# A change to a kernel

A Trainium2 kernel in raw Bass. Each change is traced through the code before it is run; then its result is given, and at the end why.

## The inputs

From the reference program:

~~~python
D_MODEL = 1024
BATCH = 1
SEQ = 512
DEPTH = 1
NSA_HEADS = 8
NSA_KV_HEADS = 2
NSA_HEAD_DIM = 64
NSA_GROUP = NSA_HEADS // NSA_KV_HEADS
NSA_WIDTH = NSA_HEADS * NSA_HEAD_DIM
CMP_BLOCK = 32
CMP_STRIDE = 16
SLC_BLOCK = 64
SLC_TOPK = 16
WINDOW = 512
Q_BLOCK = 128
FORCE_SCORE = 1e4
NEG_INF = -1e30
RWKV_HEADS = 8
RWKV_HEAD_DIM = 64
RWKV_WIDTH = RWKV_HEADS * RWKV_HEAD_DIM
DECAY_RANK = 64
ICLR_RANK = 64
VRES_RANK = 32
GATE_RANK = 128
LNX_EPS = 1e-5 * RWKV_HEAD_DIM
D_FF = 2816
CONV_WIDTH = 3
EPS = 1e-6
NSA_Q_COLS = NSA_WIDTH
NSA_KV_COLS = NSA_KV_HEADS * NSA_HEAD_DIM
NSA_GATE_COLS = NSA_HEADS * 3
RWKV_SPLITS = (RWKV_WIDTH, RWKV_WIDTH, RWKV_WIDTH, DECAY_RANK, ICLR_RANK, GATE_RANK)
RWKV_COLS = sum(RWKV_SPLITS)
MERGE_COLS = 2 * D_MODEL
IN_SPLITS = (NSA_Q_COLS, NSA_KV_COLS, NSA_KV_COLS, NSA_KV_COLS, NSA_KV_COLS, NSA_KV_COLS, NSA_KV_COLS, NSA_GATE_COLS, RWKV_COLS, MERGE_COLS)
IN_COLS = sum(IN_SPLITS)
DEPTH_2 = 2
N_MIXERS = 4
N_MOD = 9
def setup_inputs(seed=0):
    out = dict(first_inputs(seed))
    for name, value in second_inputs(seed + 1).items():
        if name != "x":
            out[name + "_2"] = value
    return out
def setup_inputs(seed=0):
    import zlib
    import numpy as np
    out = dict(_drawn_inputs(seed))
    spreads = {}
    factors = {'qk_gain': 5.349,
     'cmp_pe': 4.624,
     'rwkv_k_k': 5.445,
     'rwkv_ln_b': 8.0,
     'diff_lambda_2': 3.183,
     'diff_subln_g_2': 3.251}
    for name, (base, spread) in spreads.items():
        noise = np.random.default_rng([zlib.crc32(name.encode()), seed]).standard_normal(out[name].shape)
        drawn = base * np.exp(spread * noise) if base else spread * noise
        out[name] = __import__('jax').numpy.asarray(drawn.astype(out[name].dtype))
    for name, factor in factors.items():
        out[name] = (out[name] * factor).astype(out[name].dtype)
    return out
~~~

## The kernel

This version passes the check below. Parts that the changes do not touch are left out, as marked.

~~~python
from contextlib import ExitStack
import numpy as np
import concourse.bass as bass
from concourse import mybir
F32 = mybir.dt.float32
F32R = mybir.dt.float32r
I32 = mybir.dt.int32
ALU = mybir.AluOpType
ACT = mybir.ActivationFunctionType
AX = mybir.AxisListType
P = 128
S = 512
TT = S // P
D = 1024
KD = D // P
# ... lines 16 to 25 left out
DIFF_HEADS = 8
NEG = -1e30
DECAY = float(np.exp(-0.5))
NSA_HEADS, NSA_GROUPS = 8, 2
CMP_BLOCK, CMP_STRIDE = 32, 16
NC = (S - CMP_BLOCK) // CMP_STRIDE + 1
CHUNK = 64
NCH = S // CHUNK
RW_TILES = [0, 4, 1, 12, 13, 2, 3, 5, 6, 7, 8, 9, 10, 11]
Z_FIRST = 3
NS_UNITS = [4, 5, 6, 8, 0, 1, 2, 3, None, 7, 9]
PAIRS = 4
LNX_EPS = 1e-5 * HD
LAM_INIT = 0.8 - 0.6 * float(np.exp(-0.3))
VEC = {}
_at = 0
for _name, _n in [("norm_mix", 8), ("norm_ffn", 8), ("final_g", 8), ("pool_scale", 8), ("subln", 1),
                  ("norm_g", 48), ("conv", 132), ("mod_b", 144), ("mu", 14), ("w0", 4), ("a0", 4), ("k_k", 4),
                  ("k_a", 4), ("r_k", 4), ("ln_w", 4), ("ln_b", 4), ("qk_gain", 4)]:
    VEC[_name] = (_at, _n)
    _at += _n
NVEC = _at
CST = {}
_at = 0
for _name, _n in [("ident", 128), ("means", 128), ("pair", 128)]:
    CST[_name] = (_at, _at + _n)
    _at += _n
NCST = _at
RW_PE_HEAD = ["kss", "w", "a", "krs", "g", "tokA", "tokV", "tokB", "P1a", "P1b", "bonus", "tokK"]
RW_PE_REST = (["P2a", "+w", "+a", "P2b", "X0a", "X0b", "XSa", "XSb", "A1a", "A1b", "+kss", "X1a", "Y1a", "X1b", "Y1b",
               "A2a", "A2b", "+krs", "X2a", "Y2a", "X2b", "Y2b", "A3a", "A3b", "X3a", "Y3a", "X3b", "Y3b",
               "A4a", "A4b", "+g", "X4a", "Y4a", "X4b", "Y4b", "A5a", "A5b", "+bonus", "Y5a", "Y5b", "MV", "W", "WT", "U0", "AT"]
              + [f"s{c}" for c in range(NCH - 1)]
              + ["u", "+tokA", "y", "mean", "+tokB", "+tokV", "+P1a", "+P1b", "vss", "+tokK", "vrs"])
RW_ACT_HEAD = ["kkq", "kstd", "sw", "a", "Ep", "En", "Em", "D", "g", "tokA", "tokV", "tokB", "tokK"]
RW_ACT_REST = ["+sw", "+a", "+kkq", "X0a", "X0b", "X1a", "T1a", "X1b", "T1b", "+kstd", "X2a", "T2a", "X2b", "T2b",
               "+Ep", "+En", "X3a", "T3a", "X3b", "T3b", "+Em", "+D", "X4a", "T4a", "X4b", "T4b", "+g", "T5a", "T5b",
               "MV", "U0", "AT", "U", "y", "+tokA", "+tokB", "+tokV", "ysq", "vstd", "+tokK"]
RW_DVE_HEAD = ["kk0", "kmax", "krec", "krexp", "kkn", "cs", "rel", "dsum", "relm", "a1", "kh", "A", "B", "R", "rk", "K",
               "eye", "P1a", "P1b", "bonus"]
RW_DVE_REST = (["XT0", "+kk0", "P2a", "P2b", "+cs", "+rel", "+dsum", "L1a", "L1b",
                "+relm", "+kmax", "+krec", "+krexp", "L2a", "L2b", "+kkn", "+a1", "+kh", "L3a", "L3b",
                "+A", "+B", "L4a", "L4b", "+rk", "L5a", "L5b", "+bonus", "W", "WT"]
               + [f"S{c}" for c in range(NCH - 1)]
               + ["+eye", "yc", "+P1a", "+P1b", "vrec", "vrexp", "yn", "yb", "o"])
RW_POOL_HEAD = ["kka", "DD"]
RW_POOL_REST = ["+kka", "+K", "+R", "+DD"]
def pair_steps(head, rest):
    steps = [(x, 0) for x in head]
    for p in range(PAIRS):
        steps += [(x[1:], p + 1) if x[0] == "+" else (x, p) for x in rest if x[0] != "+" or p + 1 < PAIRS]
    return steps
# ... lines 78 to 86 stand in the diff
           "q3", "kcn", "n5", "recq", "rexp0", "rexp1", "vs", "n0", "n1", "rexp2", "rexp3", "vw", "n2", "n3",
           "add0", "add1", "max0", "sub0", "add2", "add3", "max1", "sub1"]
          + [f"{x}{j}" for j in range(2) for x in ("sum", "rec", "coef", "mask", "p")])
def upto(steps, name):
    return steps.index(name) + 1
def by_token(x):
    return x.rearrange("p (t n) -> p t n", t=TT)
ROOTS = ((0, 5), (5, 8))
SQUARE_AT = {4 * h + 12: h for h in range(6)}
SUM_AT = {4 * h + 13: h for h in range(6)}
VAR_AT = {4 * h + 14: h for h in range(5)}
HALF = S // 2
ROUNDS = [(0, 4), (4, 3), (7, 3)]
LAST = KF // 2 - 1
FFN_NORM = {2: 4, 3: 5, 4: 7}
def plan_groups():
    order = []
    for p0, n in ROUNDS:
        for p in range(max(p0, 1), p0 + n + 1):
            order += [x for x in [("g", p), ("u", p)] if x not in order and x != ("u", p0 + n)]
        if p0 + n == LAST:
            order.append(("u", LAST))
        order += [("d", (p0, n, dp)) for dp in range(KD // 2)]
    return order
GROUPS = plan_groups()
NG = len(GROUPS)
def group_kp(G):
    kind, at = GROUPS[G]
    return at[1] if kind == "d" else KD // 2
def last_before(G):
    return max([x for x in range(G) if GROUPS[x][0] == "d" and GROUPS[x][1][2] == GROUPS[G][1][2]], default=None)
DOWNS = [G for G in range(NG) if GROUPS[G][0] == "d"]
ROWS = {n: [GROUPS[G][1] for G in DOWNS if GROUPS[G][1][1] == n] for n in (4, 3)}
def slot_user(p):
    return max([G for G in DOWNS if GROUPS[G][1][0] <= p - 4 < GROUPS[G][1][0] + GROUPS[G][1][1]], default=None)
def in_turn(first, late, last):
    steps = []
    for G in range(NG):
        steps += [(x, G - 1) if x in late else (x, G) for x in first if x not in late or G]
    return steps + [(x, NG - 1) for x in last]
ST_PE = in_turn(["P1", "P5", "P3", "P6", "P4", "P2", "P7"], ("P3", "P4"), ["P3", "P4"])
ST_SPLIT = in_turn(["a", "s2", "q", "s4", "b"], ("q", "s4"), ["q", "s4"])
N_PE, N_SPLIT = len(ST_PE), len(ST_SPLIT)
PART_OF = {"P1": "a", "P5": "a", "P3": "s4", "P6": "s2", "P4": "q", "P2": "b", "P7": "b"}
DIFS = [0, 2, 1, 3]
UPS = [G for G in range(NG) if GROUPS[G][0] != "d"]
SNAPS = [(x, G) for G in UPS for x in ("s1", "s5", "s6")]
HIDS = [(x, p) for p in range(LAST) for x in "AB"] + [("plain", LAST)]
SILUS = [(x, p) for p in range(1, KF // 2) for x in ("22", "12", "21")]
PT_STEP = S - P
PT_N = PT_STEP * (TT - 1) + S
class Segment:
    def __init__(self, name, first, tile, shapes, tiles):
        self.name, self.first, self.tile, self.shapes, self.tiles = name, first, tile, shapes, tiles
def plan_stream():
# ... lines 142 to 148 left out
    segments, unit, tile = {}, 0, 0
    for name, shapes, tiles in order:
        segments[name] = Segment(name, unit, tile, shapes, tiles)
        unit, tile = unit + len(shapes), tile + tiles
# ... lines 153 to 155 left out
def plan_loads(segments):
    place, of = {}, []
    for s in segments.values():
        for n in range(fronts(s)):
            place[s.first + n] = len(of)
            of.append(s.first + n)
        if s.name.startswith("ffn"):
            f = int(s.name[3:])
            for G in range(NG):
                for e in range(2):
                    place[f, G, e] = len(of)
                    of.append((f, G, e))
        for n in range(fronts(s), len(s.shapes)):
            place[s.first + n] = len(of)
            of.append(s.first + n)
    return place, of
def build(nc, A, out):
    first_block = second_block = True
    seg = plan_stream()
    place, load_of = plan_loads(seg)
    units = [(s, n) for s in seg.values() for n in range(len(s.shapes))]
    with ExitStack() as ctx:
# ... lines 178 to 213 left out
        ident, means = cst[:, 0:128], cst[:, 128:256]
# ... lines 215 to 217 left out
        psum = ctx.enter_context(nc.psum_tensor("psum", [P, 8, S], F32))
# ... lines 219 to 282 left out
        if first_block:
            ns_in, ns2_in, rw_in = sem("ns_in"), sem("ns2_in"), sem("rw_in")
            ns_pe, ns_act, ns_dve = sem("ns_pe"), sem("ns_act"), sem("ns_dve")
# ... lines 286 to 313 left out
        if first_block:
# ... lines 315 to 319 left out
            (kx, k_n, Pc, q_n, w2_c, cadd, cmul, gl, raw_n, tri, gate_t, kcd, hid_c, cpe, stat_n, kc_n, cb, zraw, kd, Pn, turned_n,
             v_nt, rec_n, nmax_n, esum_n, coef_n, cmx, csum, gq) = mixer_phase(
                ("kx", [P, 2, CMP_BLOCK, 32], F32), ("k_n", [P, 2, S], F32), ("Pc", [P, TT, NSA_HEADS, 32], F32),
                ("q_n", [P, 4, S], F32), ("w2_c", [P, 2, P], F32), ("cadd", [P, TT, NC], F32), ("cmul", [P, TT, NC], F32),
                ("gl", [24, S], F32), ("raw_n", [P, 2, S], F32), ("tri", [P, P], F32), ("gate_t", [P, TT, 24], F32),
# ... lines 325 to 332 left out
            w1_c = turned_n[:].rearrange("p (k l n) -> p k l n", k=2, l=CMP_BLOCK)
# ... lines 334 to 411 left out
        def bank(c):
            return psum[:, c % 4, :]
# ... lines 414 to 457 left out
        def raw_part(f, name, G):
            n = group_kp(G) * P
            if name in ("a", "b"):
                return stage[:, place[f, G, "ab".index(name)] % NSTAGE, 0:2 * n]
# ... lines 462 to 517 left out
        def _(sp):
# ... lines 519 to 522 left out
            def load(c, i=0):
                c, i = fixed(c, i)
                kt, cols = shape_of(c)
                at = place[c]
# ... lines 527 to 531 left out
            def load_group(f, G):
                n, w = group_kp(G) * P, group_source(f, G)
                for e in range(2):
                    q = place[f, G, e]
# ... lines 536 to 546 left out
            for s in seg.values():
                if s.name == "mix_in":
# ... lines 549 to 553 left out
                    for dst, src in ((w1_c, "cmp_w1"), (w2_c[:], "cmp_w2"), (cpe[:], "cmp_pe"), (tri[:], "tri"),
                                     (cadd[:], "cadd"), (cmul[:], "cmul")):
                        if dst is w1_c:
# ... lines 557 to 561 left out
                    sp.wait_ge(ns_pe, upto(NS_PE, "vw"))
# ... lines 563 to 593 left out
        def _(pool):
# ... lines 595 to 675 left out
            def sum_s1(f, G):
                n, q = group_kp(G) * P, place[f, G, 0]
# ... lines 678 to 680 left out
            def sum_s3(f, G):
                n, q = group_kp(G) * P, place[f, G, 1]
# ... lines 683 to 720 left out
        def _(act):
            def hi(c, i=0):
# ... lines 723 to 726 left out
                at = place[c]
# ... lines 728 to 733 left out
                act.activation(w_hi[:, c % 2, 0:kt * cols], stage[:, at % NSTAGE, 0:kt * cols],
                               ACT.Copy).then_inc(hi_done, 1)
# ... lines 736 to 759 left out
            def round_h(n_norm, shift, also={}):
                for k in range(KD):
# ... lines 762 to 765 left out
                    if k % 2 and n_norm in FFN_NORM.values():
# ... lines 767 to 769 left out
                        act.activation(h_hi[:, k], hsum[:, k], ACT.Copy).then_inc(hhi_done, 1)
                        act.activation(hsum[:, k - 1], turn_t[(k - 1) % 4], ACT.Identity, bias=shift(k - 1)).then_inc(st_full, 1)
                        full[0] += 1
                    elif k % 2 and n_norm > 1:
# ... lines 774 to 776 left out
                        act.activation(h_hi[:, k], turn_t[k % 4], ACT.Copy).then_inc(hhi_done, 1)
                    else:
                        act.activation(h_hi[:, k], turn_t[k % 4], ACT.Identity, bias=shift(k)).then_inc(hhi_done, 1)
            def up(f):
                s, pairs = seg[f"up{f}"], PAIR[f]
                def body(i):
                    for q in range(2):
# ... lines 784 to 788 left out
                        else:
                            act.wait_ge(unit_done, s.first + 4 * i + 2 * q + 1)
                            act.activation(s_buf[:, q], bank(s.tile + 2 * q), ACT.Silu).then_inc(silu_done, 1)
                        hi(s.first + 2 * q + 3, i)
                        act.wait_ge(hid_done, p + 1)
                        act.activation(hid_hi[:, bass.ds(2 * i + q, 1), :].rearrange("p a n -> p (a n)"), hid[:, q],
                                       ACT.Copy).then_inc(hidhi_done, 1)
# ... lines 796 to 805 left out
            def ffn(f, n_norm):
                s = seg[f"ffn{f}"]
                c = s.first
                def part_hi(name, G):
                    if name in ("a", "b"):
                        q = place[f, G, "ab".index(name)]
# ... lines 812 to 830 left out
                    act.activation(w_part(0, name, group_kp(G)), raw_part(f, name, G), ACT.Copy).then_inc(st_hi, 1)
                def snap(name, G):
# ... lines 833 to 841 left out
                    act.activation(dst, gamma(G) if name == "s5" else beta(G), ACT.Copy).then_inc(st_snap, 1)
# ... lines 843 to 854 left out
                def hid_high(name, p):
# ... lines 856 to 865 left out
                    act.activation(slot_of[:, part].rearrange("p q n -> p (q n)"),
                                   hraw[:, part].rearrange("p q n -> p (q n)"), ACT.Copy).then_inc(st_hhi, 1)
                def dif_high(d):
# ... lines 869 to 874 left out
                    act.activation(dst, src, ACT.Copy).then_inc(st_dhi, 1)
# ... lines 876 to 879 left out
                act.activation(norm_t[:].rearrange("p a n -> p (a n)")[:, 0:S], bank(s.tile), ACT.Silu).then_inc(st_plain, 1)
# ... lines 881 to 884 left out
                act.activation(norm_t[:].rearrange("p a n -> p (a n)")[:, S:2 * S], bank(s.tile + 2), ACT.Silu).then_inc(st_plain, 1)
# ... lines 886 to 917 left out
                            hid_high(x, p)
                    part_hi("s4", G)
                    if G + 1 < NG:
                        part_hi("b", G + 1)
                    else:
                        hi(c + 5)
                warm(ACT.Sqrt)
                for n in range(KD):
                    if n in (0, 2):
                        hi(c + 6 + n // 2)
                    square(n_norm + 1, n)
                hi(c + 8)
                hi(c + 9)
            def mixed_out(name, n_norm, tiles=range(KD)):
                s = seg[name]
                for n in tiles:
                    if n == 0:
                        warm(ACT.Sqrt)
                    hi(s.first + n + 2)
                    square(n_norm, n)
            act.wait_ge(filled, 2)
            warm(ACT.Sqrt)
            for t in range(TT):
                act.wait_ge(x_in[t], 16)
                if t >= 2:
                    act.wait_ge(sq_done, 2 * t - 2)
                junk = (norm_t[:] if t % 2 else rexp[:].rearrange("p a t n -> p a (t n)")).rearrange("p a n -> p (a n)")
                act.activation(junk, x_tok[:, t], ACT.Square, accum_out=ostd[:, t:t + 1]).then_inc(sq_done, 2)
            def plain(name):
                return lambda k: v(name, k)
            if first_block:
                zero_shift = lambda k: zero[:, 0:1]
                root(0)
                hi(0)
                hi(1)
                act.wait_ge(tables, 16)
                round_h(0, zero_shift)
                s = seg["mix_in"]
                if second_block:
                    act.wait_ge(cond_in, 32)
                    act.activation(c_act[:], c_act[:], ACT.Silu).then_inc(c_done, 1)
                def ns(name, ins):
                    assert NS_ACT[ns_count[0]] == name, (name, NS_ACT[ns_count[0]])
                    ns_count[0] += 1
                    ins.then_inc(ns_act, 1)
                def after_ns(sem_, steps, name):
                    act.wait_ge(sem_, upto(steps, name))
                ns_count = [0]
                def square_n_of(n, src, name):
                    at = {4: 0, 5: 1, 0: 2, 1: 3, 2: 4, 3: 5}[n]
                    after_ns(ns_dve, NS_DVE, name)
                    if at >= 2:
# ... lines 970 to 975 stand in the diff
                    ns(f"h{c}", act.activation(hid_c[:, c, 0:NC], psum[:, 4 + c, 0:NC], ACT.Silu, bias=cb[:, c:c + 1]))
                def doubled(kind):
                    for g in range(NSA_GROUPS):
                        for half in range(2):
                            src = k_n[HD * g:HD * g + HD, kind]
                            ns(f"kd{4 * kind + 2 * g + half}",
                               act.activation(kd[HD * half:HD * half + HD, kind, g], src, ACT.Copy))
                hi(s.first + 2)
                hi(s.first + 3)
                if second_block:
                    act.wait_ge(lam_done, 2)
                    act.activation(lam_exp[:], lam_sum[:], ACT.Exp).then_inc(c_done, 1)
                hi(s.first + 4)
                square_n_of(4, k_n[:, 0], "ks")
                hi(s.first + 5)
                square_n_of(5, k_n[:, 1], "kw")
                compressed(0)
                hi(s.first + 6)
                square_n_of(0, q_n[:, 0], "q0")
                compressed(1)
                after_ns(ns_pe, NS_PE, "ss5")
                ns("stdk", act.activation(stat_n[:, 4:6].rearrange("p a t c -> p (a t c)"), psum[:, 6, 0:16], ACT.Sqrt,
                                          bias=eps[:, 0:1], scale=1.0 / HD))
                hi(s.first + 7)
                square_n_of(1, q_n[:, 1], "q1")
                after_ns(ns_dve, NS_DVE, "kc")
                ns("kcsq", act.activation(raw_n[:, 0, 0:NC], kc_n[:, 0:NC], ACT.Square))
                hi(s.first + 8)
                after_ns(ns_pe, NS_PE, "kcss")
                ns("kcstd", act.activation(stat_n[0:NC, 6, 0, :], psum[0:NC, 4, 0:2], ACT.Sqrt, bias=eps[0:NC, 0:1],
                                           scale=1.0 / HD))
                square_n_of(2, q_n[:, 2], "q2")
                hi(s.first + 9)
                square_n_of(3, q_n[:, 3], "q3")
                hi(s.first + 10)
                after_ns(ns_pe, NS_PE, "ss3")
                ns("stdq", act.activation(stat_n[:, 0:4].rearrange("p a t c -> p (a t c)"), psum[:, 7, 0:32], ACT.Sqrt,
                                          bias=eps[:, 0:1], scale=1.0 / HD))
                after_ns(ns_dve, NS_DVE, "n4")
                doubled(0)
                after_ns(ns_dve, NS_DVE, "kcn")
                for g in range(NSA_GROUPS):
                    for half in range(2):
                        ns(f"kcd{2 * g + half}", act.activation(kcd[HD * half:HD * half + HD, g, 0:NC],
                                                                kc_n[HD * g:HD * g + HD, 0:NC], ACT.Copy))
                act.wait_ge(unit_done, s.first + 9)
                ns("gl", act.activation(gl[:], bank(s.tile + 8)[0:24, :], ACT.Sigmoid))
                hi(s.first + 11)
                after_ns(ns_pe, NS_PE, "gt")
                ns("gt", act.activation(gate_t[:], psum[:, 6, 0:TT * 24].rearrange("p (t n) -> p t n", t=TT), ACT.Copy))
                after_ns(ns_dve, NS_DVE, "n5")
                doubled(1)
                hi(s.first + 12)
                for n, name in enumerate(("vs", "vw")):
                    after_ns(ns_pe, NS_PE, name)
                    ns(name, act.activation(v_nt[:, n], psum[:, 6 + n, :].rearrange("p (t n) -> p t n", t=TT), ACT.Copy))
                def take_z(n, src):
# ... lines 1033 to 1035 left out
                    act.activation(zraw[:, n % 2, 1:S + 1], src, ACT.Copy).then_inc(zraw_done, 1)
                    if n < 13:
                        hi(s.first + 11 + n + 2)
                def exp_c(half):
                    after_ns(ns_dve, NS_DVE, f"sub{half}")
# ... lines 1041 to 1043 left out
                take_z(0, bank(s.tile + 11))
                exp_c(0)
                exp_c(1)
                take_z(1, bank(s.tile + 12))
                take_z(2, bank(s.tile + 13))
# ... lines 1049 to 1059 left out
                def head(p, *names):
# ... lines 1061 to 1063 left out
                    for name in names:
# ... lines 1065 to 1070 left out
                        if name == "g":
                            given(p, "g")
                            rw(p, "g", act.activation(keeps[odd], psum[:, 0, :], ACT.Copy))
# ... lines 1074 to 1090 left out
                        if name[0:3] == "tok":
                            given(p, name)
                            n, b = {"A": (0, 6), "B": (1, 7), "K": (2, 0), "V": (3, 2)}[name[3]]
                            rw(p, name, act.activation(tok[:, n], psum[:, b, :].rearrange("p (c n) -> p c n", c=NCH),
                                                       ACT.Copy))
                M = 4 * NSA_HEADS
                for m in range(M + 2):
                    if m == 2:
                        for half in range(2):
                            after_ns(ns_pe, NS_PE, f"ct{half}")
                            ns(f"ct{half}", act.activation(PTc[:, half], psum[:, 4 + half, :], ACT.Copy))
                    if m >= 2:
# ... lines 1103 to 1106 left out
                        for e in range(2):
                            act.activation(pt_block(G, e, j),
                                           psum[:, 4 + e, 0:(j + 1) * P].rearrange("p (t n) -> p t n", n=P),
                                           ACT.Copy).then_inc(npt_done, 1)
# ... lines 1111 to 1134 left out
                for p in range(PAIRS):
                    head(p + 1, "sw", "a", "kkq")
                    def taken(name, dst, b, n):
                        given(p, ("Y" if name[0] == "T" else "X") + name[1:])
                        rw(p, name, act.activation(heads(dst[:, 4 * n:4 * n + 4]), psum[:, b + n, 0:4 * HD], ACT.Copy))
# ... lines 1140 to 1148 left out
                    rw(p, "MV", act.activation(MV, psum[:, 0, :], ACT.Copy))
                    given(p, "U0")
                    rw(p, "U0", act.activation(U0[:].rearrange("p c d -> p (c d)"), psum[:, 1, :],
                                               ACT.Copy))
                    given(p, "AT")
                    rw(p, "AT", act.activation(AT[:, 1:NCH - 1], psum[:, 4, :].rearrange(
                        "p (c n) -> p c n", c=NCH)[:, 1:NCH - 1], ACT.Copy))
                    given(p, "u")
                    rw(p, "U", act.activation(Ut[:].rearrange("p c d -> p (c d)"), psum[:, 1, :], ACT.Copy))
                    given(p, "y")
                    act.wait_ge(rw_pool, upto(RW_POOL, ("K", min(p + 1, PAIRS - 1))))
                    rw(p, "y", act.activation(tA[:], psum[:, 7, :], ACT.Copy))
# ... lines 1161 to 1168 left out
                for k in range(KD):
                    act.activation(o_hi[:, k], o_nsa[:, k] if k < 4 else zm[:, k - 4], ACT.Copy).then_inc(osplit_hi, 1)
                s = seg["merge"]
                for n in range(KD):
                    for j in range(4):
                        act.wait_ge(unit_done, s.first + 4 * n + j + 1)
                        if j < 2:
                            if n >= 1:
                                act.wait_ge(y_step, 3 * n - (1 if j == 0 else 0))
                            act.activation(sg[:, j], bank(s.tile + 4 * n + j), ACT.Sigmoid).then_inc(sig_done, 1)
                        hi(s.first + 4 * n + j + 2)
                    act.wait_ge(y_step, 3 * n + 3)
                    act.activation(y_hi[:, n], y_t, ACT.Copy).then_inc(yhi_done, 1)
# ... lines 1182 to 1186 left out
            if second_block:
# ... lines 1188 to 1200 left out
                for half in range(2):
                    act.wait_ge(unit_done, s.first + 2 * half + 2)
                    for tt in (0, 2):
                        act.activation(z_tok[:, tt, half * S:half * S + S], psum[:, z_bank(half, tt), :],
                                       ACT.Copy).then_inc(z_act, 1)
# ... lines 1206 to 1221 left out
                def qk_round(m):
                    act.wait_ge(roped, 3 * (m + 1))
                    act.activation(qk_hi[:, m], norm_t[:, m % 2], ACT.Copy).then_inc(qkhi_done, 1)
                def take_v(h):
                    act.wait_ge(post_done, h + 1)
                    act.activation(v_tok[:, :, h * P:(h + 1) * P],
                                   psum[:, 4, :].rearrange("p (t n) -> p t n", t=TT), ACT.Copy).then_inc(vtok_done, 1)
# ... lines 1229 to 1243 left out
                def round_o(h):
                    act.wait_ge(ot_done, h + 1)
                    act.activation(h_hi[:, h], turn_t[h % 4], ACT.Copy).then_inc(ohi_done, 1)
                for m in range(4 * DIFF_HEADS + 3):
                    if m >= 3:
# ... lines 1249 to 1255 left out
                        act.activation(PT[:, h % 2, :, j * P:(j + 1) * P],
                                       psum[:, 4, :].rearrange("p (t n) -> p t n", t=TT),
                                       ACT.Copy).then_inc(pt_done, 1)
# ... lines 1259 to 1279 left out
            for k in range(KD):
                act.wait_ge(xt_done, k + 1)
                act.activation(out_tok[:, :, k * P:(k + 1) * P],
                               psum[:, k % 4, :].rearrange("p (t n) -> p t n", t=TT), ACT.Copy).then_inc(out_copied, 1)
        @block.vector
        def _(dve):
            def lo(c, i=0):
# ... lines 1287 to 1291 left out
                dve.tensor_tensor(w_lo[:, c % 2, 0:kt * cols], stage[:, place[c] % NSTAGE, 0:kt * cols],
# ... lines 1293 to 1349 left out
            def up(f):
                s, pairs = seg[f"up{f}"], PAIR[f]
                def tap(half, c, i):
# ... lines 1353 to 1356 left out
                    src = bank(s.tile + u)
# ... lines 1358 to 1364 left out
                def body(i):
                    for q in range(2):
# ... lines 1367 to 1374 left out
                        dve.tensor_tensor(hid[:, q], s_buf[:, q], taps[:, 1] if f == 0 else bank(s.tile + 2 * q + 1),
# ... lines 1376 to 1393 left out
            def add_to_x(s, n, last_unit, gate):
                dve.wait_ge(unit_done, last_unit + 1)
                dve.scalar_tensor_tensor(out=xT[:, n], in0=bank(s.tile + n), scalar=gate(n), in1=xT[:, n],
# ... lines 1397 to 1408 left out
            def ffn(f, n_norm, layer, which):
# ... lines 1410 to 1416 left out
                def sum_s2(G):
                    n, q = group_kp(G) * P, place[f, G, 0]
# ... lines 1419 to 1424 left out
                def sum_s4(G):
                    n, q = group_kp(G) * P, place[f, G, 1]
# ... lines 1427 to 1510 left out
                def plain_hid(e):
# ... lines 1512 to 1514 left out
                    src = bank(s.tile + 2 * e + 1)
# ... lines 1516 to 1636 left out
            if first_block:
# ... lines 1638 to 1641 left out
                def ns(name, ins):
                    assert NS_DVE[ns_count[0]] == name, (name, NS_DVE[ns_count[0]])
                    ns_count[0] += 1
                    ins.then_inc(ns_dve, 1)
                def given(name):
                    dve.wait_ge(ns_pe, upto(NS_PE, name))
                def done(name):
                    dve.wait_ge(ns_act, upto(NS_ACT, name))
# ... lines 1650 to 1668 left out
                def unit(n):
                    dve.wait_ge(unit_done, s.first + n + 1)
                    return bank(s.tile + n)
                def blocks_of(n, name):
                    cut = unit(n).rearrange("p (b l) -> p l b", l=CMP_STRIDE)
                    dve.tensor_copy(kx[:, n, 0:CMP_STRIDE, 0:NC], cut[:, :, 0:NC])
                    ns(name, dve.tensor_copy(kx[:, n, CMP_STRIDE:CMP_BLOCK, 0:NC], cut[:, :, 1:NC + 1]))
                def kept(n, name, dst):
                    ns(name, dve.tensor_copy(dst, unit(n)))
# ... lines 1678 to 1721 left out
                ns("pe", dve.tensor_copy(kx[:, :, :, NC], cpe[:]))
# ... lines 1723 to 1725 left out
                blocks_of(0, "kx")
# ... lines 1727 to 1756 left out
                given("kc")
                ns("kc", dve.tensor_copy(kc_n[:, 0:NC], psum[:, 4, 0:NC]))
# ... lines 1759 to 1763 left out
                given("vc")
# ... lines 1765 to 1771 left out
                ns("vc", last)
                done("kcstd")
# ... lines 1774 to 1780 left out
                given("kcrs")
# ... lines 1782 to 1790 left out
                kept(9, "vs", raw_n[:, 0])
# ... lines 1792 to 1797 left out
                kept(10, "vw", raw_n[:, 1])
# ... lines 1799 to 2017 left out
                for n in range(KD):
                    for j in range(4):
                        u = s.first + 4 * n + j
                        dve.wait_ge(unit_done, u + 1)
                        if j == 2:
# ... lines 2023 to 2025 left out
                            dve.tensor_tensor(y_t, sg[:, 0], bank(s.tile + 4 * n + 2), ALU.mult).then_inc(y_step, 1)
                        if j == 3:
                            dve.wait_ge(sig_done, 2 * n + 2)
                            dve.tensor_tensor(sg[:, 1], sg[:, 1], bank(s.tile + 4 * n + 3), ALU.mult).then_inc(y_step, 1)
# ... lines 2030 to 2039 left out
            if second_block:
# ... lines 2041 to 2066 left out
                for n in range(KD):
                    dve.wait_ge(pool_y, n + 1)
                    dve.scalar_tensor_tensor(out=xT[:, n], in0=bank(s.tile + n), scalar=gate(0, 1)(n), in1=xT[:, n],
# ... lines 2070 to 2101 left out
                for n in range(2 * KD):
# ... lines 2103 to 2105 left out
                    dve.tensor_copy(raw[:, n % 2], bank(s.tile + n)).then_inc(raw_done, 1)
# ... lines 2107 to 2186 left out
        def _(pe):
            def product(c, i, k_tiles, acts, tile, start, stop):
# ... lines 2189 to 2193 left out
                dst = bank(tile)[0:cols, :]
# ... lines 2195 to 2199 left out
            def keep_busy(count):
                for cols in count:
                    for at in range(0, cols, 256):
                        pe.matmul(psum[:, 7, at:at + 256], ident, cst[:, 0:256], start=True, stop=True)
# ... lines 2204 to 2221 left out
            def spread_rstd(n_norm):
                pe.wait_ge(rstd_done, NORM[n_norm] + 1)
                for tt in range(TT):
                    m = pe.matmul(psum[:, 5, tt * P:(tt + 1) * P], rstd[:, tt:tt + 1].to_broadcast([P, P]), ident,
# ... lines 2226 to 2242 left out
            def first_units(s, n_norm):
                kt, cols = shape_of(s.first)
                for k in range(KD + LAG):
                    for e, at in ((0, k), (1, k - LAG)):
# ... lines 2247 to 2253 left out
                        wh, wl, dst = slot(w_hi, c, kt, cols, 2), slot(w_lo, c, kt, cols, 2), bank(s.tile + e)
# ... lines 2255 to 2346 left out
                    for k in range(2):
                        at = (2 * (n % 2) + k) * P
                        w, low = w_hi[:, u % 2, at:at + P], w_lo[:, u % 2, at:at + P]
                        high, rest = [x[:, LAST % 4, 2 * k:2 * k + 2].rearrange("p q n -> p (q n)") for x in (hid2_hi, hid2_lo)]
                        pe.matmul(dst, w, high, start=k == 0, stop=False)
                        pe.matmul(dst, w, rest, start=False, stop=False)
                        m = pe.matmul(dst, low, high, start=False, stop=k == 1)
                    m.then_inc(unit_done if n % 2 else st_tail, 1)
                for n in range(KD):
                    sum_squares(n_norm + 1, n)
            def mixed_out(name, n_norm, operands):
                s = seg[name]
                for n in range(KD):
                    if n >= 4:
                        pe.wait_ge(x_ready, KD * NORM[n_norm] + n - 3)
                    operands(n)
                    if n >= 1:
                        sum_squares(n_norm, n - 1)
                sum_squares(n_norm, KD - 1)
            pe.wait_ge(cst_in, 16)
            for tt in range(TT):
                pe.wait_ge(x_in[tt], 16)
                for k in range(KD):
                    m = pe.transpose(psum[:, 2 * tt + k // 4, k % 4 * P:(k % 4 + 1) * P], x_tok[:, tt, k * P:(k + 1) * P], ident)
                m.then_inc(turned, 1)
            if first_block:
                spread_rstd(0)
                s = seg["mix_in"]
                ns_count = [0]
                def ns(name, last):
                    assert NS_PE[ns_count[0]] == name, (name, NS_PE[ns_count[0]])
                    ns_count[0] += 1
                    last.then_inc(ns_pe, 1)
                def took(name):
                    pe.wait_ge(ns_act, upto(NS_ACT, name))
                def made(name):
                    pe.wait_ge(ns_dve, upto(NS_DVE, name))
                def turn(dst, src, rows=P):
                    for t in range(TT):
                        last = pe.transpose(dst[:, t], src[:, t * P:(t + 1) * P], ident[0:rows, 0:rows])
                    return last
                def cols_of(b, n=P):
                    return psum[:, b, 0:TT * n].rearrange("p (t n) -> p t n", t=TT)
                def unit(n):
                    product(s.first + n, 0, range(KD), (h_hi, h_lo), s.tile + n, True, True)
                head_of = pair_ones[:, 0:P:HD]
                def sums(n, b, at):
                    took(f"sq{n}")
                    for t in range(TT):
                        last = pe.matmul(psum[:, b, at + 2 * t:at + 2 * t + 2], square_n[:, n % 2, t * P:(t + 1) * P], head_of,
                                         start=True, stop=True)
                    ns(f"ss{n}", last)
# ... lines 2399 to 2408 stand in the diff
                        last = pe.transpose(psum[:, b, t * P:(t + 1) * P], rexp_n[:, n % 2, t], ident)
                    ns(f"rs{n}", last)
                def seen_c(j, b):
                    for h in range(NSA_HEADS):
                        rows = slice(HD * (h % 2), HD * (h % 2) + HD)
                        c = 32 * (h // 2)
                        last = pe.matmul(psum[:, b + h % 2, c:c + NC], q_n[rows, h // 2, j * P:(j + 1) * P],
                                         kcd[rows, h // 4, 0:NC], start=True, stop=True)
                    ns(f"cs{j}", last)
                def beside(n, first, last, dst):
                    c = s.first + 11 + n
                    if first == 0:
                        pe.wait_ge(lo_done, c + 1)
                    wh, wl = slot(w_hi, c, KD, P, 2), slot(w_lo, c, KD, P, 2)
                    for k in range(first, last):
                        pe.matmul(dst, wh[:, k], h_hi[:, k], start=k == 0, stop=False)
                        pe.matmul(dst, wh[:, k], h_lo[:, k], start=False, stop=False)
                        m = pe.matmul(dst, wl[:, k], h_hi[:, k], start=False, stop=k == KD - 1)
                    if last == KD:
                        m.then_inc(unit_done, 1)
                first_units(s, 0)
                unit(2)
                unit(3)
                sums(4, 6, 0)
                made("vx")
                unit_and_compress(4, 0)
                sums(5, 6, 8)
                unit_and_compress(5, 1)
                sums(0, 7, 0)
# ... lines 2438 to 2444 stand in the diff
                took("kcsq")
                ns("kcss", pe.matmul(psum[0:NC, 4, 0:2], raw_n[:, 0, 0:NC], head_of, start=True, stop=True))
                over_rows(4, 6)
                made("kw")
                unit(7)
                sums(2, 7, 16)
                made("kcrexp")
                ns("kcrs", pe.transpose(psum[:, 5, 0:NC], rexp_n[0:NC, 0, 0], ident[0:NC, 0:NC]))
                made("n4")
                over_rows(5, 6)
                made("q0")
                unit(8)
                sums(3, 7, 24)
                made("q1")
                unit(9)
                made("n5")
                took("gl")
                ns("gt", turn(cols_of(6, 24), gl, 24))
                over_rows(0, 4)
                over_rows(1, 5)
                made("q2")
                unit(10)
                took("gt")
                made("vs")
                ns("vs", turn(cols_of(6), raw_n[:, 0]))
                made("n0")
                over_rows(2, 4)
                made("n1")
                over_rows(3, 5)
                took("stdq")
                made("vw")
                ns("vw", turn(cols_of(7), raw_n[:, 1]))
                made("q3")
                beside(0, 0, KD, bank(s.tile + 11))
                took("kcd3")
                made("n3")
                seen_c(0, 4)
                took("vw")
                seen_c(1, 6)
                took("gl")
                beside(1, 0, 2, bank(s.tile + 12))
                made("add1")
                seen_c(2, 6)
                seen_c(3, 4)
                beside(1, 2, KD, bank(s.tile + 12))
                made("vs")
                beside(2, 0, KD, bank(s.tile + 13))
                M = 4 * NSA_HEADS
                def weigh_n(G, part):
                    pr, c = G // 2, G % 2
                    g = slice(HD * (pr // 2), HD * (pr // 2) + HD)
                    if part == 0:
                        pe.wait_ge(npt_done, 8 * (G + 1))
# ... lines 2498 to 2508 left out
                took("kd7")
# ... lines 2510 to 2515 left out
                def took(p, name):
                    pe.wait_ge(rw_act, upto(RW_ACT, (name, p)))
# ... lines 2518 to 2528 left out
                def head(p, *names):
# ... lines 2530 to 2532 left out
                    for name in names:
                        if name == "w":
                            if p >= 1:
                                took(p - 1, "tokK")
# ... lines 2537 to 2546 left out
                        if name == "kss":
                            took(p, "kkq")
# ... lines 2549 to 2553 left out
                        if name == "krs":
                            made(p, "krexp")
                            if p:
                                took(p, "sw")
                            for t in range(TT):
                                last = pe.transpose(psum[:, 0 if p else 3, t * P:(t + 1) * P], rexp_k[:, t], ident)
# ... lines 2560 to 2563 left out
                        if name[0:3] == "tok":
                            if p >= 1 and name == "tokB":
                                took(p - 1, "y")
                            if name == "tokK":
                                if p == 0:
                                    took(0, "g")
# ... lines 2570 to 2576 left out
                            for c in range(NCH):
                                for hd in heads:
                                    part = src[hd, c // 2, chunk(c % 2)] if name == "tokA" else src[hd, chunk(c)]
                                    by = DD[hd, c] if name in ("tokB", "tokK") and c < NCH - 1 else ident[hd, hd]
# ... lines 2581 to 2596 left out
                for m in range(M + 2):
# ... lines 2598 to 2608 left out
                    if n < 14:
                        if m % 3 == 0:
                            pe.wait_ge(zraw_done, n)
                        beside(n, *thirds[0], psum[:, 7, :])
                    if m >= 2:
# ... lines 2614 to 2618 left out
                        else:
                            pe.wait_ge(ns_act, upto(NS_ACT, "ct1"))
                        for e in range(2):
                            for kt in range(j + 1):
                                last = pe.transpose(psum[:, 4 + e, kt * P:(kt + 1) * P],
                                                    Pn[:, g % 2, e, kt * P:(kt + 1) * P], ident)
                        last.then_inc(nturned, 1)
                    if n < 14:
                        beside(n, *thirds[1], psum[:, 7, :])
                    if m == 1:
                        pe.wait_ge(ns_dve, upto(NS_DVE, "p1"))
                        for half in range(2):
                            for t in range(TT):
                                last = pe.transpose(psum[:, 4 + half, t * P:(t + 1) * P],
                                                    Pc[:, t, 4 * half:4 * half + 4].rearrange("p h n -> p (h n)"), ident)
                            ns(f"ct{half}", last)
# ... lines 2635 to 2660 left out
                for p in range(PAIRS):
# ... lines 2662 to 2664 left out
                    took(p, "tokV")
                    scores(p, "P2b", Kt, 2)
                    took(p, "tokA")
                    took(p, "tokB")
                    made(p, "XT0")
                    for n in range(2):
                        rw(p, "X0" + "ab"[n], each(n, 6 + n, lambda dst, hd, c: pe.matmul(
                            dst, XT[hd, c], ident[hd, hd], start=c % 4 == 0, stop=c % 4 == 3, skip_group_check=True)))
                    made(p, "P2a")
                    for n in range(2):
                        for hd in heads:
                            last = pe.matmul(psum[hd, 4 + n, 0:4 * HD], ident[hd, hd],
# ... lines 2677 to 2680 left out
                    for lev in range(1, 6):
                        for n in range(2):
                            took(p, f"X{lev - 1}" + "ab"[n])
# ... lines 2684 to 2686 left out
                        for n in range(2):
                            made(p, f"L{lev}" + "ab"[n])
                            if lev > 1:
                                took(p, f"T{lev - 1}" + "ab"[n])
# ... lines 2691 to 2695 left out
                    if more:
                        took(p + 1, "g")
                    else:
                        took(p, "tokK")
                    rw(p, "MV", all_chunks(0, lambda dst, hd, c: pe.matmul(
                        dst, MR[hd, c, 0], tok[hd, 3, c], start=True, stop=True)))
                    took(p, "T5b")
# ... lines 2703 to 2706 left out
                    took(p, "MV")
# ... lines 2708 to 2713 left out
                    for c in range(1, NCH - 1):
                        for hd in heads:
                            pe.matmul(psum[hd, 4, chunk(c)], ident[hd, hd], DD[hd, c], start=c == 1, stop=False,
# ... lines 2717 to 2727 left out
                    took(p, "U0")
# ... lines 2729 to 2744 left out
                    took(p, "AT")
# ... lines 2746 to 2755 left out
                    took(p, "U")
                    rw(p, "y", all_chunks(7, lambda dst, hd, c: pe.matmul(
                        dst, Ut[hd, c], TR[hd, c, 1], start=False, stop=c == NCH - 1, skip_group_check=True)))
                    took(p, "y")
                    rw(p, "mean", pe.matmul(psum[:, 0, :], pair_ones, tA[:], start=True, stop=True))
                    head(p + 1, "tokB", "tokV", "P1a", "P1b")
                    took(p, "ysq")
# ... lines 2763 to 2767 left out
                    for t in range(TT):
                        last = pe.transpose(psum[:, 1, t * P:(t + 1) * P], MV[:, t * P:(t + 1) * P], ident)
# ... lines 2770 to 2782 left out
                def y_unit(n):
                    if n == 0:
                        c = seg["mix_out"].first
                        pe.wait_ge(lo_done, c + 1)
                        wh, wl, dst = slot(w_hi, c, KD, P, 2), slot(w_lo, c, KD, P, 2), bank(seg["mix_out"].tile)
# ... lines 2788 to 2799 left out
            if second_block:
# ... lines 2801 to 2860 left out
                def turn_v(h, turned_p):
# ... lines 2862 to 2864 left out
                    for tt in range(TT):
                        last = pe.transpose(psum[:, 4, tt * P:(tt + 1) * P], raw_v[:, h % 2, tt * P:(tt + 1) * P], ident)
# ... lines 2867 to 2904 left out
                def spread_o(h):
# ... lines 2906 to 2908 left out
                    for tt in range(TT):
                        at = TT * h + tt
                        last = pe.matmul(psum[:, 3 * (h % 2), tt * P:(tt + 1) * P],
                                         orstd[:, at:at + 1].to_broadcast([P, P]), ident, start=True, stop=True)
                    last.then_inc(obc_done, 1)
                def first_out(k):
# ... lines 2915 to 2917 left out
                    for e in range(2):
# ... lines 2919 to 2921 left out
                        wh, wl, dst = slot(w_hi, c, kt, cols, 2), slot(w_lo, c, kt, cols, 2), bank(s.tile + e)
# ... lines 2923 to 2931 left out
                for m in range(M + 3):
# ... lines 2933 to 2936 left out
                    if m >= 3:
# ... lines 2938 to 2942 left out
                        for kt in range(TT):
                            last = pe.transpose(psum[:, 4, kt * P:(kt + 1) * P],
                                                E[g % 3][:, 0, kt * P:(kt + 1) * P], ident)
# ... lines 2946 to 2968 left out
            for k in range(KD):
# ... lines 2970 to 2972 left out
                for tt in range(TT):
                    m = pe.transpose(psum[:, k % 4, tt * P:(tt + 1) * P], y_out[:, k % 2, tt * P:(tt + 1) * P], ident)
# ... lines 2975 to 3086 left out
~~~

## The check

Each version is built for the chip and then run in the instruction-level simulator with its race detector on. The run must end, and the outputs must be finite and agree with the reference within bounds. A version can fail by a data race, a semaphore race, a deadlock, NaN or inf, wrong values, a read of memory that it has not written, or a refusal by the build. The simulator fills memory that was never written with NaN and refuses most reads of bytes that still belong to an earlier tile.

## Change 1, to the kernel above

~~~diff
--- before.py
+++ after.py
@@ -78,9 +78,9 @@
 RW_PE, RW_ACT, RW_DVE = (pair_steps(RW_PE_HEAD, RW_PE_REST), pair_steps(RW_ACT_HEAD, RW_ACT_REST),
                          pair_steps(RW_DVE_HEAD, RW_DVE_REST))
 RW_POOL = pair_steps(RW_POOL_HEAD, RW_POOL_REST)
-NS_PE = ["ss4", "c0", "ss5", "c1", "ss0", "kc", "ss1", "vc", "kcss", "rs4", "ss2", "kcrs", "rs5", "ss3", "gt", "rs0", "rs1",
+NS_PE = ["ss4", "cr0", "ss5", "c0", "cr1", "ss0", "kc", "c1", "ss1", "vc", "kcss", "rs4", "ss2", "kcrs", "rs5", "ss3", "gt", "rs0", "rs1",
          "vs", "rs2", "rs3", "vw", "cs0", "cs1", "cs2", "cs3", "ct0", "ct1"]
-NS_ACT = (["sq4", "sq5", "cb0", "h0", "sq0", "cb1", "h1", "stdk", "sq1", "kcsq", "kcstd", "sq2", "sq3", "stdq"]
+NS_ACT = (["sq4", "sq5", "cy0", "cb0", "h0", "sq0", "cy1", "cb1", "h1", "stdk", "sq1", "kcsq", "kcstd", "sq2", "sq3", "stdq"]
           + [f"kd{n}" for n in range(4)] + [f"kcd{n}" for n in range(4)] + ["gl", "gt"] + [f"kd{n}" for n in range(4, 8)]
           + ["vs", "vw", "ce0", "ce1", "ct0", "ct1"])
 NS_DVE = (["pe", "gq", "kx", "vx", "ks", "kw", "q0", "q1", "reck", "rexp4", "kc", "q2", "rexp5", "n4", "vc", "kcrec", "kcrexp",
@@ -970,6 +970,8 @@
                         after_ns(ns_pe, NS_PE, f"ss{4 + at - 2 if at < 4 else at - 4}")
                     ns(f"sq{n}", act.activation(square_n[:, at % 2], src, ACT.Square))
                 def compressed(c):
+                    after_ns(ns_pe, NS_PE, f"cr{c}")
+                    ns(f"cy{c}", act.activation(raw_n[0:32, c, 0:P], psum[0:32, 4 + c, P:2 * P], ACT.Copy))
                     after_ns(ns_pe, NS_PE, f"c{c}")
                     ns(f"cb{c}", act.activation(cb[:, c:c + 1], psum[:, 4 + c, NC:NC + 1], ACT.Copy))
                     act.wait_ge(ns_act, upto(NS_ACT, f"cb{c}"))
@@ -2399,10 +2401,15 @@
                 def unit_and_compress(n, c):
                     for k in range(KD):
                         beside(n - 11, k, k + 1, bank(s.tile + n))
+                        if c and k == 2:
+                            turn_compressed(0)
                         for place in range(4 * k, 4 * k + 4):
-                            last = pe.matmul(psum[:, 4 + c, 0:32], w1_c[:, c, place], kx[:, c, place], start=place == 0,
+                            last = pe.matmul(psum[0:32, 4 + c, P:2 * P], kx[:, c, place], w1_c[:, c, place], start=place == 0,
                                              stop=place == CMP_BLOCK - 1)
-                    ns(f"c{c}", last)
+                    ns(f"cr{c}", last)
+                def turn_compressed(c):
+                    took(f"cy{c}")
+                    ns(f"c{c}", pe.transpose(psum[:, 4 + c, 0:32], raw_n[0:32, c, 0:P], ident[0:32, 0:32]))
                 def over_rows(n, b):
                     made(f"rexp{n}")
                     for t in range(TT):
@@ -2438,7 +2445,10 @@
                 took("h0")
                 ns("kc", pe.matmul(psum[:, 4, 0:NC], w2_c[:, 0], hid_c[:, 0, 0:NC], start=True, stop=True))
                 made("ks")
-                unit(6)
+                for k in range(KD):
+                    beside(6 - 11, k, k + 1, bank(s.tile + 6))
+                    if k == 2:
+                        turn_compressed(1)
                 sums(1, 7, 8)
                 took("h1")
                 ns("vc", pe.matmul(psum[0:NC, 5, 0:P], hid_c[:, 1, 0:NC], w2_c[:, 1], start=True, stop=True))
~~~

### Trace

1. The hunks in order.
 - NS_PE gains "cr0" and "cr1". "c0" moves behind "ss5" and "c1" behind "kc".
 - NS_ACT gains "cy0" and "cy1" ahead of "cb0" and "cb1".
 - `compressed(c)` gains a wait for `cr{c}` and a Copy from `psum[0:32, 4 + c, P:2 * P]` to `raw_n[0:32, c, 0:P]`.
 - `unit_and_compress` swaps the matmul operands, writes bank 4+c columns 128:256 on 32 partitions, signals `cr{c}`, and for c=1 calls `turn_compressed(0)` at k=2.
 - `turn_compressed(c)` waits for `cy{c}` and transposes `raw_n[0:32, c, 0:P]` into `psum[:, 4 + c, 0:32]`.
 - `unit(6)` becomes eight `beside` calls with `turn_compressed(1)` at k=2.

2. Do the name lists match the program order? On PE: `sums(4,6,0)` gives ss4, unit 4 gives cr0, `sums(5,6,8)` gives ss5. Unit 5 gives c0 at k=2 and cr1 at its end. Then come ss0, kc, c1 inside unit 6, ss1 and vc. NS_PE reads "ss4, cr0, ss5, c0, cr1, ss0, kc, c1, ss1, vc". On ACT: sq4, sq5, cy0, cb0, h0, sq0, cy1, cb1, h1, stdk, as listed. The `assert` lines hold. All waits go through `upto`, so the counts follow: cr0 is 2, c0 is 4, cr1 is 5 and c1 is 8; cy0 is 3 and cy1 is 7.

3. Is the algebra kept? The Trainium skill (TensorE) gives `lhsT.T @ rhs`. The old product was w1ᵀ·kx, [128,32]. The new one has stationary `kx[:, c, place]` [128,32] and moving `w1_c[:, c, place]`, and yields kxᵀ·w1, [32,128], matching `psum[0:32, 4 + c, P:2 * P]`. Places 0 to 31 run four per k: 0..3 at k=0, 8..11 at k=2, 28..31 at k=7. `start` is true at place 0 and `stop` at place 31. The transpose restores [128,32]. NC = (512-32)/16+1 = 31, so columns 0:31 are the tokens and column 31 is the position term that DVE writes with `kx[:, :, :, NC]`. The reads of `cb` (column 31) and `h` (0:31) meet the same values as before.

4. Are the operands legal? All are F32. The cr output is 512 bytes within one bank, starting at partition 0. Copy reads PSUM and writes SBUF on ACT, 32 partitions by 128 on both sides. The transpose takes [32,128] with `ident[0:32, 0:32]`, the same form as `turn(cols_of(6, 24), gl, 24)`, and its output is fp32. The shapes close.

5. Does the interleaving damage an accumulation? At k=2 of unit 5 two groups are open: unit 5 in its own bank, one of 0 to 3, and cr1 in bank 5. The c0 transpose goes to bank 4, whose cr0 group has stopped. During unit 6, c1 goes to bank 5 after cr1 has stopped, while the open group is in `bank(s.tile + 6)`. A transpose clears bits only in its own bank, so neither open sum is touched. Clearing bits in bank 4 leaves the cr0 data in place, and it has already been copied by then.

6. Can PE and ACT meet in one bank? cy0 reads bank 4 after cr0. PE meanwhile writes bank 6 (ss5), unit 5's bank and bank 5 (cr1). It returns to bank 4 only after `took(f"cy{c}")`. Then cb0 and h0 read bank 4 after c0, and the next write there, kc, follows `took("h0")`. For c=1, cy1 reads bank 5 while PE writes banks 7 and 4 and unit 6's bank. c1 waits for cy1, and vc follows `took("h1")`. These waits separate the accesses by bank. The earlier use of columns 128:256 was the x transposes and the `rstd` spread in bank 5. All of `h_hi`, which `first_units` consumes, derives from those, so it lies before cr0.

7. Is `raw_n` free? cy0 writes plane 0 and c0 reads it. The next printed writer is kcsq, which sits after `after_ns(ns_pe, NS_PE, "c0")` on ACT and also waits for DVE "kc", itself behind PE kc. `kept(9, "vs", raw_n[:, 0])` comes later still, after unit 9. Plane 1: cy1 writes it, c1 reads it, and `kept(10, "vw", raw_n[:, 1])` waits for unit 10, issued after c1 on PE; matmuls complete in program order by the Trainium skill (TensorE), and PE had already taken cy1. The transpose reads exactly the 32×128 values that cy wrote. The placement made by `mixer_phase` is left out, so an overlay of raw_n with an earlier tile cannot be checked. `kx` and `k_n`, from the same call, are already in use at that point.

8. Does unit 6 lose a wait by leaving `product`? `beside(6 - 11, ...)` forms c = s.first+11-5 = s.first+6. At first=0 it waits for `lo_done` at c+1. At last=8 it increments `unit_done` once. `made("ks")` still stands before it and releases the bank that unit 2 used four tiles earlier. The three products per k include both low halves. Some lines of `product` are left out, but units 4 and 5 already run through `beside` in the same way.

9. Is there a cycle around c0? PE at k=2 of unit 5 needs cy0. ACT reaches cy0 after hi(5) and sq5, and cy0 needs cr0. PE already needed sq5 for ss5, and hi(5) for unit 5. Then ACT waits for c0, which PE issues without any further wait. hi(6), after h0, is needed only for unit 6. No cycle.

10. Is there a cycle around c1? PE needs sq0, then h0, then "ks", then lo(6), then cy1. ACT order is h0, hi(6), sq0, cy1, and then the wait for c1. sq0 needs "q0" (unit 4) and ss4; cy1 needs cr1, the end of unit 5. All precede c1. After c1, ACT runs cb1, h1, stdk (ss5, already signalled), hi(7) and sq1, which `sums(1, 7, 8)` takes after unit 6. That closes on the two printed queues.

11. Could DVE close a loop? stdk now stands behind unit 6's third trip, and so behind lo(6). If DVE waited for stdk in "reck" before issuing lo(6), it would block. NS_DVE puts "q0" and "q1" before "reck", and hi(6) has been issued on ACT before sq0. The position of lo(6) among those steps is left out. The weight slot for lo(6) frees after unit 4, well before "q1" (unit 5), so the natural place is ahead of "reck". No printed line shows the cycle.

12. Are later users affected? `kx` and `w1_c` are last read at cr1, before the retained signal c1, so any wait on c1 covers more than before. `turn_compressed` calls `took` before its later redefinition with two arguments, so the name resolves to the one-argument form, as in `sums`.

13. Weighing: lists, shapes, bank order and reuse of raw_n all close. The riskiest new access is cy{c} and its transpose through `raw_n`, closed by `took(f"cy{c}")` and the ACT wait on `c{c}` before kcsq. What remains is the unseen place of lo(6) against "reck" and the unseen memory placement of raw_n. The forecast is a pass.

Verdict before the run: it passes the check (chance of passing: 87 in 100).

### Result

The version passed the check. It also gave the right result on a Trainium2 chip.

## Why change 1 passed

A near version failed with a data race:

~~~text
PsumBankConflict: PSUM bank conflict (core 0): PE WRITE(psum) and the earlier Activation READ(psum) both use PSUM bank 4, partitions 0-31, and nothing orders them: the earlier instruction is Activation instruction #74 and engine PE is only synchronized with Activation instructions through #71.
Prior Instruction I-2144 : ACT Activation wait:S[ns_pe]>=28 out=[dt.float32@turned_n_set+6656:[[8192, 128], [1, 512]]] in=[dt.float32@psum_set+2048:[[4096, 128], [1, 512]], 0, 1, 0] func=ActivationFunctionType.Copy  update:S[ns_act]++1
[cut]
~~~

From that version to this one:

~~~diff
--- before.py
+++ after.py
@@ -81,5 +81,5 @@
 NS_PE = ["ss4", "cr0", "ss5", "c0", "cr1", "ss0", "kc", "c1", "ss1", "vc", "kcss", "rs4", "ss2", "kcrs", "rs5", "ss3", "gt", "rs0", "rs1",
          "vs", "rs2", "rs3", "vw", "cs0", "cs1", "cs2", "cs3", "ct0", "ct1"]
-NS_ACT = (["sq4", "sq5", "ct0", "cb0", "h0", "sq0", "ct1", "cb1", "h1", "stdk", "sq1", "kcsq", "kcstd", "sq2", "sq3", "stdq"]
+NS_ACT = (["sq4", "sq5", "cy0", "cb0", "h0", "sq0", "cy1", "cb1", "h1", "stdk", "sq1", "kcsq", "kcstd", "sq2", "sq3", "stdq"]
           + [f"kd{n}" for n in range(4)] + [f"kcd{n}" for n in range(4)] + ["gl", "gt"] + [f"kd{n}" for n in range(4, 8)]
           + ["vs", "vw", "ce0", "ce1", "ct0", "ct1"])
@@ -972,5 +972,5 @@
                 def compressed(c):
                     after_ns(ns_pe, NS_PE, f"cr{c}")
-                    ns(f"ct{c}", act.activation(raw_n[0:32, c, 0:P], psum[0:32, 4 + c, P:2 * P], ACT.Copy))
+                    ns(f"cy{c}", act.activation(raw_n[0:32, c, 0:P], psum[0:32, 4 + c, P:2 * P], ACT.Copy))
                     after_ns(ns_pe, NS_PE, f"c{c}")
                     ns(f"cb{c}", act.activation(cb[:, c:c + 1], psum[:, 4 + c, NC:NC + 1], ACT.Copy))
@@ -2409,5 +2409,5 @@
                     ns(f"cr{c}", last)
                 def turn_compressed(c):
-                    took(f"ct{c}")
+                    took(f"cy{c}")
                     ns(f"c{c}", pe.transpose(psum[:, 4 + c, 0:32], raw_n[0:32, c, 0:P], ident[0:32, 0:32]))
                 def over_rows(n, b):
~~~

`upto` returns `steps.index(name) + 1`, the place of a name's first occurrence, so by the code every step name in `NS_ACT` that a wait looks up must occur there only once. The list already ends in "ct0", "ct1", the copies `ns(f"ct{half}", act.activation(PTc[:, half], psum[:, 4 + half, :], ACT.Copy))`. Before reusing banks 4 and 5, PE waits on `pe.wait_ge(ns_act, upto(NS_ACT, "ct1"))`. This version calls the new copies "cy0" and "cy1", so that wait is for 36, the last step.

The near version called them "ct0" and "ct1". The first "ct1" is then step 7, reached long before. The `assert` lines in `ns` still pass, since they compare position by position. The message's earlier instruction waits for `S[ns_pe]>=28`, which is "ct0" in `NS_PE`, and reads all 512 columns from psum_set+2048, that is bank 4: the late `PTc` copy for half 0. The PE write is not named. Likely it is `pe.transpose(psum[:, 4 + e, kt * P:(kt + 1) * P],` in the loop, which that wait guards. The Trainium skill (PSUM) says two engines in one bank and quadrant at once raise an error without arbitration; the near version was not run on a chip as far as is printed.

The trace in hindsight. Steps 2, 6 and 7 carry the pass: list order, the bank waits and the reuse of `raw_n`. The recount agrees: cr0 2, c0 4, cr1 5, c1 8, cy0 3, cy1 7. What the trace missed is the risk shown by the near version: step 2 checked the order against the `assert` lines and never checked whether a new name repeats an old one, though `upto` takes the first match. Step 11 rested on the left-out place of lo(6), and step 7 left the placement by `mixer_phase` open. The simulator pass shows no deadlock and no overlay fault there in this version; the printed chip run separately gave the right result.

To carry over. When a change adds named steps to a list whose wait counts come from `steps.index(name) + 1`, check that each new name is absent from that list, since an order `assert` accepts a repeated name while later waits on it fall to the earlier count.
